# A change to a kernel

A Trainium2 kernel in raw Bass. Each change is traced through the code before it is run; then its result is given, and at the end why.

## The inputs

From the reference program:

~~~python
D_MODEL = 2048
BATCH = 1
SEQ = 256
DEPTH = 2
HEAD_DIM = 128
ATTN_WIDTH = D_MODEL // 2
N_Q_HEADS = ATTN_WIDTH // HEAD_DIM
N_KV_HEADS = max(1, N_Q_HEADS // 4)
GQA_GROUP = N_Q_HEADS // N_KV_HEADS
KV_WIDTH = N_KV_HEADS * HEAD_DIM
WINDOW = 128
BLOCK = 128
GMLP_WIDTH = D_MODEL - ATTN_WIDTH
GMLP_HEAD_DIM = 128
N_GMLP_HEADS = GMLP_WIDTH // GMLP_HEAD_DIM
CHUNK = 128
IN_WIDTH = ATTN_WIDTH + 2 * KV_WIDTH + 2 * GMLP_WIDTH
D_FF = 5632
CONV_WIDTH = 3
ROPE_THETA = 10000.0
EPS = 1e-6
MASK_VALUE = -1e30
DEPTH_2 = 1
CTX_LEN = 256
GRID_W = 64
N_MOD = 6
D_MIX = D_MODEL
HY_W = D_MIX // 2
HY_GROUPS = 8
HY_ORDER = 2
HY_PROJ = (HY_ORDER + 1) * HY_W
HY_CONV = 3
HY_POS_EMB = 33
HY_FILT_H = 64
HY_TARGET = 1e-2
HY_FAST = 0.3
HY_SLOW = 1.5
SSD_W = D_MIX - HY_W
SSD_HEADDIM = 64
SSD_HEADS = SSD_W // SSD_HEADDIM
SSD_GROUPS = 2
SSD_HPG = SSD_HEADS // SSD_GROUPS
SSD_STATE = 128
SSD_CONV = 3
SSD_CHUNK = 128
SSD_XBC = SSD_W + 2 * SSD_GROUPS * SSD_STATE
def setup_inputs(seed=0):
    out = dict(first_inputs(seed))
    for name, value in second_inputs(seed + 1).items():
        if name != "x":
            out[name + "_2"] = value
    return out
def setup_inputs(seed=0):
    import zlib
    import numpy as np
    out = dict(_drawn_inputs(seed))
    spreads = {}
    factors = {'norm1_g': 3.058,
     'q_norm_g': 8.0,
     'k_norm_g': 8.0,
     'sink': 8.0,
     'sgu_ln_g': 8.0,
     'sgu_ln_b': 8.0,
     'b_s': 7.067,
     'attn_out_g': 5.664,
     'sgu_out_g': 5.943,
     'norm2_g': 5.311,
     'conv_b': 8.0,
     'ctx_2': 6.403,
     'c_ctx_2': 8.0,
     'norm1_w_2': 11.172,
     'hy_conv_b_2': 37.171,
     'filt_freq_2': 2.672,
     'hy_norm_w_2': 56.856,
     'ssd_conv_b_2': 64.0,
     'ssd_d_2': 64.0,
     'ssd_norm_w_2': 56.0,
     'norm2_w_2': 11.215}
    for name, (base, spread) in spreads.items():
        noise = np.random.default_rng([zlib.crc32(name.encode()), seed]).standard_normal(out[name].shape)
        drawn = base * np.exp(spread * noise) if base else spread * noise
        out[name] = jnp.asarray(drawn.astype(out[name].dtype))
    for name, factor in factors.items():
        out[name] = (out[name] * factor).astype(out[name].dtype)
    return out
~~~

## The kernel

This version passes the check below. Parts that the changes do not touch are left out, as marked.

~~~python
import math
import numpy as np
D, TOK, TT, P = 2048, 256, 2, 128
KT = D // P
CH = 512
NS = 4
HD, NQ, NKV = 128, 8, 2
DFF = 5632
FT = DFF // P
NPAIR = DFF // CH
EPS = 1e-6
HYW = SSW = 1024
HY_EMB, HY_HID = 33, 64
NH, PH = 16, 64
# ... lines 15 to 46 left out
def program(nc, t, out):
# ... lines 48 to 52 left out
    ds = bass.ds
# ... lines 54 to 60 left out
    def sbt(name, shape, dtype=F32, at=None):
        return sb(name, shape, dtype, at)[0]
# ... lines 63 to 65 left out
        r, at = sb(f"w_raw{s}", [P, 4, CH])
# ... lines 67 to 69 left out
        r, at = sb(f"w_hi{s}", [P, 4, CH], F32R)
# ... lines 71 to 176 left out
    at = lambda kb: U + int(kb * 1024)
# ... lines 178 to 193 left out
    xs = [sbt(f"xs_{n}", [P, TT, SSW], at=at(88 + 8 * i)) for i, n in enumerate(("x", "ctx"))]
    zg = sbt("zg", [P, TT, SSW], at=at(96))
    states = sbt("states", [P, 2, SSW], at=at(104))
    bcT = sbt("bcT", [P, 4, TOK], at=at(48))
    b_ctx = sbt("b_ctx", [P, TT, TOK], at=at(52))
    dtn = [sbt(f"dt_{n}", [P, 4, 32], at=at(54 + i / 2)) for i, n in enumerate(
        ("raw", "abs", "exp", "w", "w2", "series", "relu", "dt", "da", "cum", "wc"))]
    dt_raw, dt_abs, dt_exp, dt_w, dt_w2, dt_q, dt_relu, dt_v, dt_da, dt_cum, dt_wc = dtn
    dt_T = sbt("dt_T", [32, 2, TOK], at=at(48))
# ... lines 203 to 210 stand in the diff
    flt_decay = sbt("flt_decay", [P, TT, FC], at=at(104))
    flt_w = sbt("flt_w", [HY_HID, 2, FC], at=at(106))
    flt_b = [sbt(f"flt_b{i}", [P, FC], at=at((108, 111)[i])) for i in range(2)]
    flt_r = sbt("flt_r", [P, FC], at=at(110))
    Yf = [[sbt(f"Yf{c}{i}", [P, TT, CH], at=at(32 + 8 * c + 4 * i)) for i in range(2)] for c in range(2)]
    Yt = [sbt(f"Yt{i}", [P, TT, CH], at=at(48 + 4 * i)) for i in range(2)]
# ... lines 217 to 233 left out
    masks = sbt("masks_sb", [P, 5, P], at=at_cos)
# ... lines 235 to 237 left out
    ps = lambda n: nc.alloc_psum_tensor(n, [P, CH], F32)
    acc = [[ps(f"acc{p}{i}") for i in range(TT)] for p in range(2)]
    tb = [ps(f"turn{i}") for i in range(2)]
    side = [ps("side0"), ps("side1")]
    sem = nc.alloc_semaphore
# ... lines 243 to 247 left out
    t_full = [sem(f"t_full{b}") for b in range(2)]
    t_free = [sem(f"t_free{b}") for b in range(2)]
# ... lines 250 to 265 left out
    staged2, params2, ctx_in, ssd_in, filt_in = sem("staged2"), sem("params2"), sem("ctx_in"), sem("ssd_in"), sem("filt_in")
    idft_in, fnorm_in, x_up = sem("idft_in"), sem("fnorm_in"), sem("x_up")
    dft_in, flt_in, flt_taps, k_made, k_stored, k_in = (sem(n) for n in ("dft_in", "flt_in", "flt_taps", "k_made", "k_stored", "k_in0"))
    k_in = [k_in, sem("k_in1")]
    mt_used, y_done = sem("mt_used"), sem("y_done")
    diag_s, part2_hi, part2_lo = sem("diag_s"), sem("part2_hi"), sem("part2_lo")
# ... lines 272 to 278 stand in the diff
    sin_arg, sin_s, spec_s = sem("sin_arg"), sem("sin_s"), sem("spec_s")
    yf_s, conv_s, gdiag_s = sem("yf_s"), sem("conv_s"), sem("gdiag_s")
    n2_s = sem("n2_s")
    hid_hi, hid_sq, hid_lo, final_s = sem("hid_hi"), sem("hid_sq"), sem("hid_lo"), sem("final_s")
    rows_done, gained_s, final_a = sem("rows_done"), sem("gained_s"), sem("final_a")
# ... lines 284 to 291 left out
    def spread(after, first):
        order = []
        for n in range(11):
            order.append(f"p{n}")
            if n in after:
                order.append(f"a{first + after.index(n)}")
        return order
    def halves(slots, first):
        return {i: (first + k // 2, k % 2) for k, i in enumerate(slots)}
# ... lines 301 to 307 left out
    ADA_BLOCK, ADA_GATE = 18, 20
    ADA_BOTH = 8
    UP_L = len(UP_ORDER)
    PRODUCT_AT, ADA_AT, UP_AT, at_ = {}, {}, [], 0
    for l in range(2):
        for stage, orders in (("in", IN_ORDER), ("o", O_ORDER), ("up", None), ("dn", DN_ORDER)):
# ... lines 314 to 335 left out
    UL = U_UP + 4 * NPAIR
# ... lines 337 to 354 left out
        count, last = {"in": (4, 7), "o": (16, 1), "dn": (DN, 4)}[stage]
# ... lines 356 to 362 left out
    def val(engine, v):
        return v if isinstance(v, int) else engine.snap(v)
# ... lines 365 to 411 left out
    ADA2 = {FIRST[j] + 2: (ADA_BLOCK + (j - SHARED) // 4, (j - SHARED) % 4) for j in range(SHARED, 12)}
    def pieces_of(j):
        return [(FIRST[j] + i, q) for i, q in enumerate([0] if j == DT else range(4) if j < SHARED else (0, 1, None, 2, 3))]
    def ring(n, q=0):
        return n % NS, q * (MLP_L // NS) + (R2 + n // NS)
    def numbered(names, first):
        return {n: (i % 2, first + i // 2) for i, n in enumerate(names)}
# ... lines 419 to 425 left out
    order = ["tab", "tab2", "f1", "f2"] + [("ctx", i) for i in range(8)]
    order += [("nm", 0)] + [("x", i) for i in range(6)] + [("nm", 1), ("x", 6), ("x", 7), ("nm", 2)]
    NM_AHEAD = {("F", 0, "c"): 3, ("B", 0, "c"): 4, ("F", 1, "c"): 5, ("B", 1, "c"): 6, ("F", 2, "x"): 7}
    for n in list(range(3)) + list(HY_CH):
        streams = "xc" if n < 3 else "x"
        for way, units in (("F", lambda s: tiles_of((n, s)) // 2), ("B", lambda s: back_units((n, s)))):
            for s in streams:
# ... lines 433 to 439 stand in the diff
    UNITS = numbered(order, UL + 2)
    assert len(order) % 2 == 0
    MLP_U = UL + 2 + len(order) // 2
    uses = [[], []]
    for n in range(SHARED):
# ... lines 445 to 451 left out
    for z, pairs in enumerate(Z_PAIRS):
        for m, p in enumerate(pairs):
            if p < 2:
                uses[p].append(("Z", z, m))
    for c in range(4):
        uses[c % 2].append(("out", c))
    USES = {u: (p, counts[p] + i) for p in range(2) for i, u in enumerate(uses[p])}
    MLP_A = [counts[p] + len(uses[p]) for p in range(2)]
    side_uses = [[], []]
    for b in range(2):
        for s in range(8):
            side_uses[b] += [("h", s), ("dft", s)]
        side_uses[b] += (["cum"], ["dt"])[b] + [("state", d) for d in range(2)] + ([("ada", ADA_BLOCK), ("ada", ADA_BLOCK + 1)], [])[b] + ["CB"] + [("off", g, i) for g in range(2) for i in range(TT)]
        side_uses[b] += [("conv", o, c) for o in range(2) for c in range(2)]
        side_uses[b] += (["root"], [])[b]
    SIDE = [{u: k for k, u in enumerate(side_uses[b])} for b in range(2)]
    def z_banks(z, m):
        p = Z_PAIRS[z][m]
        return acc[p] if p < 2 else [tb[UNITS["z", z, i][0]] for i in range(TT)]
    hid_banks = [[*acc[0], *acc[1]], [*tb, *side]]
    sum_banks, SUM_AT = [tb, acc[0], acc[1]], [1, 2, 1, 0]
# ... lines 473 to 483 left out
    def table_rows(l):
# ... lines 485 to 488 left out
        pairs.append((staged[r0:r0 + 8, 0], t["b_s"][ds(l, 1)].rearrange("o h p -> (o h) p")))
# ... lines 490 to 496 left out
    def _(sp):
        def piece(src, s, r, n=4):
# ... lines 499 to 507 left out
        for dst, src in table_rows(0)[5:]:
            sp.dma_start(dst, src).then_inc(staged_in, 16)
        x_chunk(0)
        def stage_tables(l):
            for b in range(2):
                sp.wait_ge(t_full[b], unit(l - 1, U_TAB + b)[1])
            for dst, src in table_rows(l):
                sp.dma_start(dst, src).then_inc(staged_in, 16)
        def stage_tables2():
            for b in range(2):
                sp.wait_ge(t_full[b], unit(1, U_TAB + b)[1])
# ... lines 519 to 525 left out
        for l in range(2):
            def ada_load(a):
                piece(rows(w_ada2, a % 4 * CH, 4, (l * ADA_LAYER + a // 4) * CH), *place(ADA_AT[l, a]))
            for c, col in enumerate(IN_COLS):
# ... lines 530 to 541 left out
                if c == 0:
                    for dst, src in (
                        (gqk[:, 0], t["q_norm_g"][ds(l, 1)]), (gqk[:, 1], t["k_norm_g"][ds(l, 1)]),
                    ):
                        sp.dma_start(dst, src.rearrange("o (h d) -> o h d", h=2).to_broadcast([P, 2, 64])).then_inc(params, 16)
                    for dst, name, n in ((sink, "sink", NQ), (ln_g, "sgu_ln_g", 1024), (ln_b, "sgu_ln_b", 1024)):
                        sp.dma_start(dst[:], t[name][ds(l, 1)].to_broadcast([P, n])).then_inc(params, 16)
                    sp.dma_start(ws_raw[:], t["w_s"][ds(l, 1)].rearrange("o h p q -> p (o h) q")).then_inc(params, 16)
# ... lines 550 to 568 left out
            for c in range(4):
# ... lines 570 to 578 left out
                if (l, c) == (1, 2):
                    for u in ("tab", "tab2"):
                        sp.wait_ge(t_free[UNITS[u][0]], UNITS[u][1] + 1)
                    sp.dma_start(dft[:], t["dft"]).then_inc(dft_in, 16)
                    sp.dma_start(fdft[:], t["fdft"]).then_inc(dft_in, 16)
                    sp.dma_start(masks[:], t["masks"]).then_inc(dft_in, 16)
# ... lines 585 to 596 left out
        sp.dma_start(dt_b[:], t["dt_bias_2"].rearrange("o d h -> o (d h)").to_broadcast([P, 32])).then_inc(params2, 16)
        sp.dma_start(a_log[:], t["a_log_2"].rearrange("o d h -> o (d h)").to_broadcast([P, 32])).then_inc(params2, 16)
        sp.dma_start(d_res[:], t["ssd_d_2"].to_broadcast([P, NH])).then_inc(params2, 16)
        def filter_load(s):
# ... lines 601 to 605 left out
            sp.dma_start(flt_b[s % 2][:], t["hy_bias_2"][:, o, ch].to_broadcast([P, FC])).then_inc(flt_in, 16)
# ... lines 607 to 618 left out
        for j, (col, _, _) in enumerate(CHUNKS):
# ... lines 620 to 700 left out
    def _(act_):
# ... lines 702 to 706 left out
        def gained_hi(l, u0, n, col, dst):
            for i in range(n // 2):
                b, k = unit(l, u0 + i)
                act_.wait_ge(t_full[b], k)
                for j in range(2):
                    kt = 2 * i + j
                    nc.scalar.activation(dst(kt), tb[b][:, j * TOK:(j + 1) * TOK], ACT.Copy,
                                         scale=table[:, col + kt:col + kt + 1]).then_inc(part_hi, 1)
# ... lines 715 to 764 left out
        for r0, n, src in ((0, 16, t["c_2"][0]), (16, 16, t["c_ctx_2"])):
# ... lines 766 to 768 left out
        for dst, src in table_rows(0)[:5]:
# ... lines 770 to 778 left out
        for l in range(2):
# ... lines 780 to 783 left out
            def exponentials(g):
                act_.wait_ge(smax, l * 2 + g + 1)
                for i in range(TT):
                    for h in range(4):
                        nc.scalar.activation(scores[g][:, i, h], scores[g][:, i, h], ACT.Exp,
                                             bias=neg_max[:, g, i, h:h + 1], accum_out=sums[:, g, i, h:h + 1])
# ... lines 790 to 877 left out
            def centre(j, c):
                tk = l * (UL // 2) + j * 2 + (U_UP // 2 + 2 + c)
                for u in range(2):
                    act_.wait_ge(t_full[u], tk)
                    if c == 0 and u == 0:
                        act_.wait_ge(act_s, l * NPAIR + j + 1)
                    for f in range(2 * u, 2 * u + 2):
                        at = j * 4 + (44 * c + f)
                        nc.scalar.activation(cv[c][:, f], tb[u][:, (f % 2) * TOK:(f % 2 + 1) * TOK], ACT.Identity,
                                             scale=table[:, ds(at + (T_CW + 88), 1)], bias=table[:, ds(at + T_CB, 1)]).then_inc(conv_id, 1)
            def gate_values(sl, r):
                act_.wait_ge(w_free[sl][1], r + 1)
                for k in range(TT):
                    nc.scalar.activation(y[1][:, k], acc[l][k][:], ACT.Copy, scale=x_rstd[:, k:k + 1]).then_inc(acc_free[l], 1)
            def up_pair(j, before, off, rb, i, q0, total):
# ... lines 893 to 910 left out
                for k in range(TT):
                    nc.scalar.activation(y[0][:, k], acc[1 - l][k][:], ACT.Copy, scale=x_rstd[:, k:k + 1]).then_inc(acc_free[1 - l], 1)
# ... lines 913 to 921 left out
            def act_hi(i):
                ks = slice(4 * DN_KT[i], 4 * DN_KT[i] + 4)
                nc.scalar.activation(ah[:, ks], act[:, ks], ACT.Copy).then_inc(ah_s, 1)
# ... lines 925 to 953 left out
        def split_hi2(n, q=0):
            s, r = ring(n, q)
            for h in range(2):
                act_.wait_ge(w_loaded[s][h], r * 16)
                v = (lambda w: dt_view(w, h)) if n == FIRST[DT] else lambda w: w[:, 2 * h:2 * h + 2]
                nc.scalar.activation(v(hi[s]), v(raw[s]), ACT.Copy).then_inc(w_hi[s][h], 1)
# ... lines 960 to 963 left out
        def centre2(n, s):
            cv_ = conv_buffers(n, s)[1]
            for u in range(tiles_of((n, s)) // 2):
                b, k = UNITS["F", n, s, u]
                act_.wait_ge(t_full[b], k)
                for f in range(2 * u, 2 * u + 2):
                    v = CHUNKS[n][1] + f
                    a = nc.scalar.activation(cv_[:, f], tb[b][:, (f % 2) * TOK:(f % 2 + 1) * TOK], ACT.Identity,
                                             scale=table2[:, V_CW + 36 + v:V_CW + 37 + v], bias=table2[:, V_CB + v:V_CB + v + 1])
                a.then_inc(conv2_mid, 1)
        def back2(n, s):
            for i in range(back_units((n, s))):
                b, k = UNITS["B", n, s, i]
                act_.wait_ge(t_full[b], k)
                if (n, s) == (2, "c"):
                    nc.scalar.activation(b_ctx[:].rearrange("p t n -> p (t n)"), tb[b][:], ACT.Silu).then_inc(t_free[b], 1)
                else:
                    nc.scalar.activation(conv_dest(n, s, i), tb[b][:], ACT.Silu if n < 3 else ACT.Copy).then_inc(t_free[b], 1)
        split_hi2(2)
        act_.wait_ge(rstd, 18)
        nc.scalar.activation(x_n[:, 0], x_sb[:, 0], ACT.Copy, scale=x_rstd[:, 0:1]).then_inc(xn_ready, 1)
        split_hi2(3)
        whole_features([("x", i) for i in range(8)], in_f, in_h)
        for j in range(12):
            for n, s in pieces_of(j):
# ... lines 989 to 998 left out
                if (j, s) == (SHARED, 1):
                    for u in range(2):
                        b, k = UNITS["F", 2, "x", u]
                        act_.wait_ge(t_free[b], k + 1)
                    nc.scalar.activation(bcT[:], cvB[0][:], ACT.Silu).then_inc(bc_s, 1)
                if (j, s) == (SHARED, 2):
                    act_.wait_ge(params2, 48)
                    nc.scalar.activation(a_log[:], a_log[:], ACT.Exp)
                    act_.wait_ge(dt_abs_s, 1)
                    nc.scalar.activation(dt_exp[:], dt_abs[:], ACT.Exp, scale=-1.0).then_inc(dt_exp_s, 1)
                if (j, s) == (SHARED, 3):
# ... lines 1010 to 1016 stand in the diff
                        nc.scalar.activation(states[:, s // 2, g * CH:(g + 1) * CH], side[g][:], ACT.Copy).then_inc(side_free[g], 1)
            sl, r = ring(pieces_of(j)[-1][0])
            if j == DT:
                p, _ = USES["in", DT, "c"]
                act_.wait_ge(dt_ctx_s, 1)
                nc.scalar.activation(dt_T[:, 1], acc[p][0][0:32, 0:TOK], ACT.Copy).then_inc(acc_free[p], 1)
                p, _ = USES["in", DT, "x"]
                act_.wait_ge(w_free[sl][1], r + 1)
                nc.scalar.activation(dt_T[:, 0], acc[p][0][0:32, 0:TOK], ACT.Copy).then_inc(acc_free[p], 1)
                continue
            act_.wait_ge(w_free[sl][1], r + 1)
            for st_ in ("xc" if j < SHARED else "x"):
                p, k = USES["in", j, st_]
                for i in range(TT):
                    if j >= SHARED + 6:
                        o = (j - SHARED - 6) * CH
                        a = nc.scalar.activation(zg[:, i, o:o + CH], acc[p][i][:], ACT.Silu)
                    else:
# ... lines 1035 to 1050 stand in the diff
            a.then_inc(gdiag_s, 1)
        gate_diagonal(0)
        gate_diagonal(1)
        for i in range(4):
            b, k = UNITS["g", i]
            act_.wait_ge(t_full[b], k)
            nc.scalar.activation(g_rows[0][:, i * CH:(i + 1) * CH], tb[b][:], ACT.Copy).then_inc(t_free[b], 1)
# ... lines 1058 to 1064 left out
        for name, kt0, col in (("ssd", 8, V_SSD), ("hy", 0, V_HY)):
# ... lines 1066 to 1068 left out
            for i in range(4):
                b, k = UNITS[name, i]
                act_.wait_ge(t_full[b], k)
# ... lines 1072 to 1079 left out
        def scaled_chunk(c):
            for u in (2 * c, 2 * c + 1):
                b, k = UNITS["n2", u]
                act_.wait_ge(t_full[b], k)
# ... lines 1084 to 1100 left out
        def hidden(q, last):
            kq = q * 4 if last else act_.snap(q * 4)
            for n in range(32):
                if not (last and n >= 30):
                    s, r = ring(mlp_product(n + 2), q)
                    for h in range(2):
                        act_.wait_ge(w_loaded[s][h], r * 16)
                        nc.scalar.activation(hi[s][:, 2 * h:2 * h + 2], raw[s][:, 2 * h:2 * h + 2], ACT.Copy).then_inc(w_hi[s][h], 1)
                if n % NS == 1 and 1 <= n // NS <= 4:
                    c = n // NS - 1
                    for u in range(2):
                        if u == 0:
                            act_.wait_ge(hid_sq, kq + (c + 1))
                        nc.scalar.activation(hid_h[:, 4 * c + 2 * u:4 * c + 2 * u + 2].rearrange("p k n -> p (k n)"), y2[c % 2][:, u], ACT.Copy).then_inc(hid_hi, 1)
# ... lines 1115 to 1122 left out
                if n == MLP_ROWS:
                    act_.wait_ge(gate_full, q + 1)
                    nc.scalar.activation(g_rows[1][:, ds(q * CH, CH)], side[1][:], ACT.Copy).then_inc(gate_rows, 1)
# ... lines 1126 to 1128 left out
        for i in range(TT):
# ... lines 1130 to 1133 left out
            for c in range((3, 2)[i]):
                ch = slice(c * CH, (c + 1) * CH)
                nc.scalar.activation(x_g[:, i, ch], x_g[:, i, ch], ACT.Copy, scale=x_rstd[:, i:i + 1]).then_inc(final_a, 1)
# ... lines 1137 to 1140 left out
    def _(dve):
        def split_lo(s, r, n=4):
            for h in range(2):
                ks = slice(2 * h, min(2 * h + 2, n))
                dve.wait_ge(w_hi[s][h], r)
                nc.vector.tensor_tensor(lo[s][:, ks], raw[s][:, ks], hi[s][:, ks].bitcast(F32), ALU.subtract).then_inc(w_lo[s][h], 1)
# ... lines 1147 to 1163 left out
        def modulate(i, both):
            dve.wait_ge(ada_post, i + 1)
            if both:
                nc.vector.tensor_tensor(mod[:, ds(i * 4, 4)], side[0][:, 0:8].rearrange("p (f c) -> p f c", c=2),
                                        b_ada[:, ds(i * 4, 4)].unsqueeze(2).to_broadcast([P, 4, 2]), ALU.add).then_inc(ada_mod, 1)
            else:
                nc.vector.tensor_tensor(mod[:, ds(i * 4, 4), 0], side[0][:, 0:4], b_ada[:, ds(i * 4, 4)], ALU.add).then_inc(ada_mod, 1)
        def add_to_x(l, stage, c, n):
# ... lines 1172 to 1174 left out
            for i in range(TT):
                at = x_sb[:, i, ds(c * CH, CH)]
                nc.vector.tensor_tensor(at, at, acc[p][i][:], ALU.add).then_inc(acc_free[p], 1)
        nc.vector.memset(cond_rows[:], 0.0).then_inc(first_clear, 1)
        nc.vector.memset(staged[:], 0.0).then_inc(staged_clear, 1)
        for s in range(NS):
            for h in range(2):
                dve.sem_inc(w_free[s][h], 1)
        for s in (*acc_free, *t_free, act_s, ada_mod, gate_rows):
            dve.sem_inc(s, 1)
        dve.wait_ge(t_full[1], 1)
# ... lines 1186 to 1236 left out
        def ada(l, a, half):
# ... lines 1238 to 1259 left out
        for l in range(2):
# ... lines 1261 to 1267 left out
            def head_sums(heads, n, at, scale, bias):
                ss = head_ss[:, at:at + TT * n]
                nc.vector.tensor_tensor(squares[:, :, 0:n], qk[:, :, heads:heads + n], qk[:, :, heads:heads + n], ALU.mult)
                dve.drain()
                nc.vector.tensor_reduce(ss.rearrange("p (t h) -> p t h", t=TT), squares[:, :, 0:n], X_AXIS, ALU.add)
                dve.drain()
                return nc.vector.tensor_scalar(ss, ss, scale, bias, ALU.mult, ALU.add)
# ... lines 1275 to 1570 left out
        def step_logs():
# ... lines 1572 to 1589 left out
            nc.vector.scalar_tensor_tensor(dt_da[:], dt_v[:], -1.0, a_log[:].unsqueeze(1).to_broadcast([P, 4, 32]), ALU.mult, ALU.mult).then_inc(da_s, 1)
# ... lines 1591 to 1598 left out
        def filter_taps(s):
            for b in range(2):
                dve.wait_ge(side_full[b], SIDE[b]["h", s] + 1)
            two = lambda b: side[b][:].rearrange("p (t n) -> p t n", t=TT)
            nc.vector.tensor_tensor(flt_h0[:], two(0), flt_decay[:], ALU.mult).then_inc(side_free[0], 1)
            nc.vector.scalar_tensor_tensor(flt_q[:, 0], two(1)[:, 0], not_first[:], flt_decay[:, 0], ALU.mult, ALU.mult)
            nc.vector.tensor_tensor(flt_q[:, 1], two(1)[:, 1], flt_decay[:, 1], ALU.mult).then_inc(side_free[1], 1)
# ... lines 1606 to 1616 left out
        def filter_spectrum(s):
            b, k = UNITS["nm", s]
            dve.wait_ge(t_full[b], k)
# ... lines 1620 to 1623 left out
            for m, dst in enumerate((flt_q, flt_h0)):
                dve.wait_ge(side_full[m], SIDE[m]["dft", s] + 1)
                nc.vector.tensor_tensor(dst[:], side[m][:].rearrange("p (t n) -> p t n", t=TT),
                                        flt_r[:].unsqueeze(1).to_broadcast([P, TT, FC]), ALU.mult).then_inc(side_free[m], 1)
# ... lines 1628 to 1641 left out
        for i in range(8):
# ... lines 1643 to 1647 left out
            nc.vector.tensor_tensor(in_l[:, two], in_f[:, two], in_h[:, two].bitcast(F32), ALU.subtract).then_inc(part2_lo, 1)
        dve.sem_inc(mt_used, 2)
        def last_modulation(i):
            dve.wait_ge(side_full[0], SIDE[0]["ada", i] + 1)
            nc.vector.tensor_tensor(mod[:, 4 * i:4 * i + 4, 0], side[0][:, 0:4], b_ada[:, 4 * i:4 * i + 4], ALU.add).then_inc(side_free[0], 1)
        for j in range(12):
            for n, s in pieces_of(j):
                if n > 0:
                    filter_first(n)
                if n + 2 in ADA2:
                    i, q = ADA2[n + 2]
                    sl, r = ring(n + 2)
                    for h in range(2):
                        dve.wait_ge(w_loaded[sl][h], r * 16)
                        c_sums(ada_last[i - ADA_BLOCK], raw[sl][:, 2 * h:2 * h + 2], 4 * q + 2 * h, 2).then_inc(w_hi[sl][h], 1)
                        dve.drain().then_inc(w_lo[sl][h], 1)
                        dve.sem_inc(w_free[sl][h], 1)
# ... lines 1665 to 1685 left out
                if (j, s) == (SHARED + 1, 3):
                    dve.wait_ge(side_free[0], SIDE[0]["cum"] + 1)
                    nc.vector.tensor_tensor(dt_wc[:, 0:2], dt_cum[:, 2:4], dt_v[:, 2:4], ALU.mult)
                    dve.drain()
                    for d in range(2):
                        nc.vector.tensor_tensor(by_head(xw[d]), by_head(xs[1]), per_head(dt_wc[:, 0:2, d * NH:(d + 1) * NH]), ALU.mult).then_inc(xw_s, 1)
                if (j, s) == (11, 1):
                    b, k = UNITS["B", 9, "x", 1]
                    dve.wait_ge(t_free[b], k + 1)
                    for d in range(2):
                        nc.vector.tensor_tensor(by_head(xdt[d]), by_head(xs[0]), per_head(dt_v[:, 0:2, d * NH:(d + 1) * NH]), ALU.mult)
                    nc.vector.tensor_tensor(by_head(xs[0]), by_head(xs[0]),
                                            d_res[:].unsqueeze(1).to_broadcast([P, TT, NH]).unsqueeze(3).to_broadcast([P, TT, NH, PH]), ALU.mult)
        last_modulation(ADA_BLOCK + 1)
        block_scales((2,))
        LE, GT, ONES, LT, GE = range(5)
        for g in range(2):
            dve.wait_ge(side_full[g], SIDE[g]["CB"] + 1)
            for d, blocks in enumerate((((0, 0, LE), (0, 1, None), (1, 1, LE)), ((1, 0, None), (1, 1, GE), (0, 0, GE)))):
                for n, (si, li, m) in enumerate(blocks):
                    o = cbm[:, g, d, n * P:(n + 1) * P]
                    src = side[g][:, si * TOK + li * P:si * TOK + (li + 1) * P]
                    if m is None:
                        a = nc.vector.tensor_copy(o, src)
# ... lines 1710 to 1738 stand in the diff
                for d in range(2):
                    dve.wait_ge(side_full[d], SIDE[d]["off", g, i] + 1)
                    nc.vector.tensor_tensor(off_t[d][:].rearrange("p (h w) -> p h w", w=PH), side[d][:].rearrange("p (h w) -> p h w", w=PH),
                                            dt_cum[:, i, d * NH + 8 * g:d * NH + 8 * g + 8].unsqueeze(2).to_broadcast([P, 8, PH]), ALU.mult).then_inc(side_free[d], 1)
                for d in range(2):
                    dve.drain()
                    nc.vector.tensor_tensor(xs[0][:, i, ch], xs[0][:, i, ch], off_t[d][:], ALU.add)
                dve.drain()
                dve.wait_ge(y_done, g + 1)
                a = nc.vector.tensor_tensor(xs[0][:, i, ch], xs[0][:, i, ch], acc[g][i][:], ALU.add)
# ... lines 1749 to 1751 left out
        def spectra(z):
            o, c = z // 2, z % 2
            ch = slice(c * CH, (c + 1) * CH)
            for m in range(2):
                for ft in range(TT):
                    src = z_banks(z, m)[ft]
                    if Z_PAIRS[z][m] == 2:
                        b, k = UNITS["z", z, ft]
                        dve.wait_ge(t_full[b], k)
# ... lines 1761 to 1764 left out
                    if Z_PAIRS[z][m] == 2:
                        a.then_inc(t_free[UNITS["z", z, ft][0]], 1)
# ... lines 1767 to 1772 left out
        def convolved(z):
            o, c = z // 2, z % 2
            ch = slice(c * CH, (c + 1) * CH)
            for i in range(TT):
                dve.wait_ge(side_full[i], SIDE[i]["conv", o, c] + 1)
                nc.vector.tensor_tensor(hy[0][:, i, ch], side[i][:], hy[1 + o][:, i, ch], ALU.mult).then_inc(side_free[i], 1)
            dve.drain().then_inc(conv_s, 1)
        def mix_low(m):
            name, kt0, col = (("ssd", 8, V_SSD), ("hy", 0, V_HY))[m]
# ... lines 1782 to 1796 left out
        nc.vector.tensor_tensor(y_groups, y_groups, rstd2[:, 0, 0:4].unsqueeze(2).to_broadcast([P, 4, CH]), ALU.mult).then_inc(mix_s, 1)
# ... lines 1798 to 1813 left out
        nc.vector.tensor_tensor(z_groups, z_groups, rstd2[:, 1].unsqueeze(2).to_broadcast([P, 16, P]), ALU.mult).then_inc(mix_s, 1)
# ... lines 1815 to 1841 left out
        dve.wait_ge(side_full[0], SIDE[0]["root"] + 1)
        for i in range(8):
            two = n2_f[:, 2 * i:2 * i + 2]
            nc.vector.tensor_tensor(two, two, side[0][:, 0:TOK].unsqueeze(1).to_broadcast([P, 2, TOK]), ALU.mult).then_inc(n2_s, 1)
# ... lines 1846 to 1848 left out
        def hidden(q, last):
            hq = 8 * q if last else dve.snap(q * 8)
            for n in range(32):
                if not (last and n >= 30):
                    s, r = ring(mlp_product(n + 2), q)
                    for h in range(2):
                        ks = slice(2 * h, 2 * h + 2)
                        dve.wait_ge(w_hi[s][h], r)
                        nc.vector.tensor_tensor(lo[s][:, ks], raw[s][:, ks], hi[s][:, ks].bitcast(F32), ALU.subtract).then_inc(w_lo[s][h], 1)
                if n % NS == 1 and 1 <= n // NS <= 4:
                    c = n // NS - 1
                    for u in range(2):
                        dve.wait_ge(hid_hi, hq + (2 * c + u + 1))
                        two = slice(4 * c + 2 * u, 4 * c + 2 * u + 2)
                        nc.vector.tensor_tensor(hid_l[:, two].rearrange("p k n -> p (k n)"), y2[c % 2][:, u],
                                                hid_h[:, two].rearrange("p k n -> p (k n)").bitcast(F32), ALU.subtract).then_inc(hid_lo, 1)
                if n % NS == 3:
# ... lines 1866 to 1879 left out
                    else:
# ... lines 1881 to 1884 left out
                        for f in range(4):
                            part = y2[p][:, f // 2, f % 2 * TOK:(f % 2 + 1) * TOK]
# ... lines 1887 to 1930 left out
    def _(pe):
# ... lines 1932 to 1960 left out
        def fill(u):
            b, k = UNITS[u]
            pe.wait_ge(t_free[b], k)
            return b
# ... lines 1965 to 1992 left out
        for l in range(2):
# ... lines 1994 to 2142 left out
            for c in range(4):
                p = take_acc("dn", c)
                for i in range(DN):
# ... lines 2146 to 2162 left out
                    if (l, c) == (1, 2) and i in (3, 6):
# ... lines 2164 to 2170 left out
                        last.then_inc(t_full[b], 1)
# ... lines 2172 to 2194 left out
        def product_features(n, k0, banks, q):
            s, r = ring(n, q)
            for k in range(4):
# ... lines 2198 to 2200 left out
                for f in range(4):
                    cols = slice(f * P, (f + 1) * P)
                    both = banks[f][:].rearrange("p (a n) -> p a n", a=2)
                    own = banks[f][:, 0:TOK]
# ... lines 2205 to 2227 left out
        def turn_dt():
# ... lines 2229 to 2231 left out
            for m in range(2):
                for i in range(TT):
                    at_ = 32 * (2 * m + i)
                    last = nc.tensor.transpose(o[:, at_:at_ + 32], dt_T[:, m, i * P:(i + 1) * P], ident[0:32, 0:32])
            last.then_inc(side_full[1], 1)
        def take(use):
            p, k = USES[use]
            pe.wait_ge(acc_free[p], k)
            return p
# ... lines 2241 to 2246 left out
        def fill_side(b, use):
            k = SIDE[b][use]
            if k > 0:
                pe.wait_ge(side_free[b], k)
            return side[b]
# ... lines 2252 to 2268 left out
        LE, GT, ONES, LT, GE = range(5)
        def running_sums():
            o = fill_side(0, "cum")
            pe.wait_ge(da_s, 1)
            for m in range(2):
                near = ((LE, GE), (GT, LT))[m]
                for i in range(TT):
                    for d in range(2):
                        at_ = 64 * m + 32 * i + NH * d
                        other = (i == 1) == ((m == 0) == (d == 0))
                        col = lambda k: dt_da[:, 2 * m + k, d * NH:(d + 1) * NH]
# ... lines 2280 to 2285 stand in the diff
            for g in range(2):
                o = fill_side(g, ("state", d))
                for i in range(TT):
                    last = nc.tensor.matmul(o[:], b_ctx[:, i, g * P:(g + 1) * P], xw[d][:, i, g * CH:(g + 1) * CH], start=(i == 0), stop=(i == 1))
                last.then_inc(side_full[g], 1)
        def last_total(i):
            sl, r = ring(max(n for n in ADA2 if ADA2[n][0] == i))
            o = fill_side(0, ("ada", i))
            pe.wait_ge(w_free[sl][1], r + 1)
            for f in range(4):
                last = nc.tensor.matmul(o[:, f:f + 1], ada_last[i - ADA_BLOCK][:, f * P:(f + 1) * P], one[:], start=True, stop=True)
            last.then_inc(side_full[0], 1)
        def filter_visit(slot):
            if slot in FLT_A:
# ... lines 2300 to 2303 left out
                for d in range(2):
                    o = fill_side(d, ("h", s))
                    for tt in range(TT):
                        last = nc.tensor.matmul(o[:, tt * FC:(tt + 1) * FC], hdn[1][:, tt * P:(tt + 1) * P], flt_w[:, d], start=True, stop=True)
                    last.then_inc(side_full[d], 1)
            if slot in FLT_B:
# ... lines 2310 to 2314 left out
                last.then_inc(t_full[b], 1)
                for m, src in enumerate((flt_sum, flt_dif)):
# ... lines 2317 to 2319 left out
                    last.then_inc(side_full[m], 1)
        pe.wait_ge(dft_in, 48)
        for j in range(12):
# ... lines 2323 to 2334 left out
            for n, s in pieces_of(j):
# ... lines 2336 to 2350 left out
                if (j, s) == (SHARED + 4, 1):
                    last_total(ADA_BLOCK)
# ... lines 2353 to 2363 left out
                    end_states(s // 2)
        last_total(ADA_BLOCK + 1)
        pe.wait_ge(bc_s, 1)
        for g in range(2):
            o = fill_side(g, "CB")
# ... lines 2369 to 2409 stand in the diff
                    o = fill_side(d, ("off", g, i))
                    nc.tensor.matmul(o[:], bcT[:, 2 + g, i * P:(i + 1) * P], states[:, d, g * CH:(g + 1) * CH], start=True, stop=True).then_inc(side_full[d], 1)
        def spread_gate(i):
            b = fill(("g", i))
            pe.wait_ge(gdiag_s, i + 1)
            for f in range(4):
                last = nc.tensor.matmul(tb[b][:, f * P:(f + 1) * P], masks[:, ONES], g_diags[i % 2][:, f], start=True, stop=True)
            last.then_inc(t_full[b], 1)
        def transform(z, m):
# ... lines 2419 to 2421 left out
            if Z_PAIRS[z][m] < 2:
                take(("Z", z, m))
            else:
                for i in range(TT):
                    fill(("z", z, i))
            for ft in range(TT):
                for tt in range(TT):
                    last = nc.tensor.matmul(z_banks(z, m)[ft][:], dft[:, m, tt, ft * P:(ft + 1) * P], hy[0][:, tt, c * CH:(c + 1) * CH], start=(tt == 0), stop=(tt == 1))
                if Z_PAIRS[z][m] == 2:
                    last.then_inc(t_full[UNITS["z", z, ft][0]], 1)
                else:
                    last.then_inc(spec_s, 1)
        def inverse(z):
            o, c = z // 2, z % 2
            pe.wait_ge(yf_s, z + 1)
            for i in range(TT):
# ... lines 2438 to 2441 left out
                last.then_inc(side_full[i], 1)
# ... lines 2443 to 2486 left out
        last.then_inc(side_full[0], 1)
# ... lines 2488 to 2564 left out
~~~

## The check

Each version is built for the chip and then run in the instruction-level simulator with its race detector on. The run must end, and the outputs must be finite and agree with the reference within bounds. A version can fail by a data race, a semaphore race, a deadlock, NaN or inf, wrong values, a read of memory that it has not written, or a refusal by the build. The simulator fills memory that was never written with NaN and refuses most reads of bytes that still belong to an earlier tile.

## Change 1, to the kernel above

~~~diff
--- before.py
+++ after.py
@@ -203,8 +203,8 @@
     xw = [sbt(f"xw{i}", [P, TT, SSW], at=at(72 + 8 * i)) for i in range(2)]
     xdt = [sbt(f"xdt{i}", [P, TT, SSW], at=at(32 + 8 * i)) for i in range(2)]
     off_t = [sbt(f"off_t{i}", [P, CH], at=at(60 + 2 * i)) for i in range(2)]
-    dlh = [sbt(f"dlh{i}", [P, 2, 3 * P], at=at(3 * i)) for i in range(2)]
-    decays = [sbt(f"decays{i}", [P, 2, 3 * P], at=at(6 + 3 * i)) for i in range(2)]
+    dt_cs = sbt("dt_cs", [P, 96], at=at(59.5))
+    decays = [sbt(f"decays{i}", [P, 2, 3 * P], at=at(3 * i)) for i in range(4)]
     cbm = sbt("cbm", [P, 2, 2, 3 * P], at=at(12))
     FC = 256
     flt_h0, flt_q, flt_sum, flt_dif = (sbt(n, [P, TT, FC], at=at(80 + 2 * i)) for i, n in enumerate(("flt_h0", "flt_q", "flt_sum", "flt_dif")))
@@ -272,7 +272,7 @@
     conv2_mid, bc_s = sem("conv2_mid"), sem("bc_s")
     dt_ctx_s = sem("dt_ctx_s")
     dt_abs_s, dt_exp_s, da_s, cum_s = sem("dt_abs_s"), sem("dt_exp_s"), sem("da_s"), sem("cum_s")
-    xw_s, dlh_s, mt_s = sem("xw_s"), sem("dlh_s"), sem("mt_s")
+    xw_s, capped_s, mt_s = sem("xw_s"), sem("capped_s"), sem("mt_s")
     side_full = [sem(f"side_full{b}") for b in range(2)]
     side_free = [sem(f"side_free{b}") for b in range(2)]
     gate2_s, ssd_sq, mix_s = sem("gate2_s"), sem("ssd_sq"), sem("mix_s")
@@ -433,7 +433,7 @@
                 if (way, n, s) in NM_AHEAD:
                     order.append(("nm", NM_AHEAD[way, n, s]))
                 order += [(way, n, s, u) for u in range(units(s))]
-    order += [("E", h, d) for h in range(NH) for d in range(2)]
+    order += [("E", h) for h in range(NH)]
     order += [("g", i) for i in range(4)]
     order += [("z", 1, i) for i in range(TT)] + [("ssd", i) for i in range(4)] + [("z", 2, i) for i in range(TT)]
     order += [("hy", i) for i in range(4)] + [("n2", i) for i in range(8)]
@@ -1010,7 +1010,8 @@
                     back2(2, "c")
                 if (j, s) == (SHARED + 1, 1):
                     act_.wait_ge(side_full[0], SIDE[0]["cum"] + 1)
-                    nc.scalar.activation(dt_cum[:].rearrange("p t h -> p (t h)"), side[0][:, 0:P], ACT.Exp).then_inc(side_free[0], 1)
+                    nc.scalar.activation(dt_cum[:].rearrange("p t h -> p (t h)"), side[0][:, 0:P], ACT.Exp)
+                    nc.scalar.activation(dt_cs[:], side[0][:, P:P + 96], ACT.Copy).then_inc(side_free[0], 1)
                 if j == SHARED + 2 and s % 2 == 1:
                     for g in range(2):
                         act_.wait_ge(side_full[g], SIDE[g]["state", s // 2] + 1)
@@ -1035,16 +1036,25 @@
                         cols = 256 if (j, st_) == (2, "c") else CH
                         a = nc.scalar.activation(conv_buffers(j, st_)[0][:, i, 0:cols], acc[p][i][:, 0:cols], ACT.Copy)
                 a.then_inc(acc_free[p], 1)
-        for g in range(2):
-            with act_.Fori(0, 4) as hp:
-                for m in range(2):
-                    h = act_.snap(hp * 2 + (8 * g + m))
-                    for d in range(2):
-                        b, k = UNITS["E", 0, d]
-                        if d == 0:
-                            act_.wait_ge(mt_used, h + 1)
-                        act_.wait_ge(t_full[b], h + k)
-                        nc.scalar.activation(decays[m][:, d], tb[b][:, 0:3 * P], ACT.Exp).then_inc(t_free[b], 1)
+        def head_decays(h):
+            b, k = UNITS["E", h]
+            w, e = decays[h % 4], tb[b]
+            act_.wait_ge(t_full[b], k)
+            if h >= 4:
+                act_.wait_ge(mt_used, h - 1)
+            for i in range(TT):
+                nc.scalar.activation(w[:, 1, (2 - i) * P:(3 - i) * P], e[:, (2 + i) * P:(3 + i) * P], ACT.Relu, scale=-1.0,
+                                     bias=dt_cs[:, 32 + NH * i + h:33 + NH * i + h])
+            nc.scalar.activation(w[:, 0, P:2 * P], e[:, P:2 * P], ACT.Exp, bias=dt_cs[:, 64 + h:65 + h])
+            nc.scalar.activation(w[:, 1, 0:P], e[:, 2 * P:3 * P], ACT.Exp, bias=dt_cs[:, 80 + h:81 + h])
+            act_.drain()
+            nc.scalar.activation(w[:, 1, P:], w[:, 1, P:], ACT.Exp, scale=-1.0)
+            act_.wait_ge(capped_s, h + 1)
+            own = w[:, 0].rearrange("p (n q) -> p n q", n=3)[:, 0:3:2]
+            nc.scalar.activation(own, own, ACT.Exp).then_inc(t_free[b], 1)
+        act_.drain()
+        for h in range(NH):
+            head_decays(h)
         def gate_diagonal(i):
             for f in range(4):
                 a = nc.scalar.activation(g_diags[i % 2][:, f], ident[:], ACT.Copy, scale=mod[:, 32 + 4 * i + f, 0:1])
@@ -1710,29 +1720,26 @@
                     else:
                         a = nc.vector.tensor_tensor(o, src, masks[:, m], ALU.mult)
             a.then_inc(side_free[g], 1)
-        def head_steps(h, m):
-            step = lambda i, d: dt_da[:, i, ds(h + d * NH, 1)]
-            nc.vector.tensor_scalar(dlh[m][:, 0, 0:P], masks[:, GT], step(0, 0), None, ALU.mult)
-            nc.vector.tensor_scalar(dlh[m][:, 0, P:], masks[:, GT:ONES + 1].rearrange("p m q -> p (m q)"), step(1, 0), None, ALU.mult)
-            nc.vector.tensor_scalar(dlh[m][:, 1, 0:P], masks[:, LT], step(1, 1), None, ALU.mult)
-            nc.vector.tensor_scalar(dlh[m][:, 1, P:], masks[:, ONES:LT + 1].rearrange("p m q -> p (m q)"), step(0, 1), None, ALU.mult).then_inc(dlh_s, 1)
-        def head_products(h, g, m):
-            for d in range(2):
-                b, k = UNITS["E", 0, d]
-                dve.wait_ge(t_free[b], h + (k + 1))
-            nc.vector.tensor_tensor(decays[m][:], decays[m][:], cbm[:, g], ALU.mult).then_inc(mt_s, 1)
-        head_steps(0, 0)
-        for g in range(2):
-            dve.drain()
-            with dve.Fori(0, 4 - g) as hp:
-                head_steps(dve.snap(hp * 2 + (8 * g + 1)), 1)
-                head_products(dve.snap(hp * 2 + 8 * g), g, 0)
-                head_steps(dve.snap(hp * 2 + (8 * g + 2)), 0)
-                head_products(dve.snap(hp * 2 + (8 * g + 1)), g, 1)
-            if g == 1:
-                head_steps(NH - 1, 1)
-                head_products(NH - 2, g, 0)
-                head_products(NH - 1, g, 1)
+        def head_capped(h):
+            b, k = UNITS["E", h]
+            dve.wait_ge(t_full[b], k)
+            if h >= 4:
+                dve.wait_ge(mt_used, h - 1)
+            for i in range(TT):
+                a = nc.vector.tensor_scalar(decays[h % 4][:, 0, 2 * i * P:(2 * i + 1) * P], tb[b][:, i * P:(i + 1) * P],
+                                            dt_cs[:, NH * i + h:NH * i + h + 1], 0.0, ALU.subtract, ALU.min)
+            a.then_inc(capped_s, 1)
+        def head_products(h):
+            b, k = UNITS["E", h]
+            dve.wait_ge(t_free[b], k + 1)
+            nc.vector.tensor_tensor(decays[h % 4][:], decays[h % 4][:], cbm[:, h // 8], ALU.mult).then_inc(mt_s, 1)
+        dve.drain()
+        head_capped(0)
+        head_capped(1)
+        for h in range(NH):
+            head_products(h)
+            if h + 2 < NH:
+                head_capped(h + 2)
         for g in range(2):
             for i in range(TT):
                 ch = slice(g * CH, (g + 1) * CH)
@@ -2280,6 +2287,9 @@
                         last = nc.tensor.matmul(o[:, at_:at_ + NH], masks[:, near[d]], col(i), start=True, stop=not other)
                         if other:
                             last = nc.tensor.matmul(o[:, at_:at_ + NH], masks[:, ONES], col(1 - i), start=False, stop=True)
+            for d in range(2):
+                for at_, m, i in ((32 * d, (LE, GE)[d], 0), (32 * d + NH, (LE, GE)[d], 1), (64 + NH * d, (GT, LT)[d], d)):
+                    last = nc.tensor.matmul(o[:, P + at_:P + at_ + NH], masks[:, m], dt_da[:, i, d * NH:(d + 1) * NH], start=True, stop=True)
             last.then_inc(side_full[0], 1)
         def end_states(d):
             pe.wait_ge(xw_s, d + 1)
@@ -2369,41 +2379,32 @@
             for i in range(TT):
                 last = nc.tensor.matmul(o[:, i * TOK:(i + 1) * TOK], bcT[:, g, i * P:(i + 1) * P], bcT[:, 2 + g], start=True, stop=True)
             last.then_inc(side_full[g], 1)
-        def head_sums(h, m):
-            pe.wait_ge(dlh_s, h + 1)
+        def head_sums(h):
+            b = fill(("E", h))
             for d in range(2):
-                b, k = UNITS["E", 0, d]
-                pe.wait_ge(t_free[b], h + k)
-                near, w = (LE, GE)[d], dlh[m]
-                own = ((0, 0), (2 * P, P)) if d == 0 else ((P, 0), (2 * P, 2 * P))
-                across = P if d == 0 else 0
-                for at_, l0 in own:
-                    nc.tensor.matmul(tb[b][:, at_:at_ + P], w[:, d, l0:l0 + P], masks[:, near], start=True, stop=True)
-                part = 2 * P if d == 0 else P
-                nc.tensor.matmul(tb[b][:, across:across + P], w[:, d, 0:P], masks[:, ONES], start=True, stop=False)
-                last = nc.tensor.matmul(tb[b][:, across:across + P], w[:, d, part:part + P], masks[:, near], start=False, stop=True)
-                last.then_inc(t_full[b], 1)
-        def head_outputs(h, g, m, at_):
+                for i in range(TT):
+                    step = dt_da[:, i, d * NH + h:d * NH + h + 1].to_broadcast([P, P])
+                    last = nc.tensor.matmul(tb[b][:, (2 * d + i) * P:(2 * d + i + 1) * P], step, masks[:, (LE, GE)[d]], start=True, stop=True)
+            last.then_inc(t_full[b], 1)
+        def head_outputs(h):
+            g, at_ = h // 8, h % 8 * PH
             pe.wait_ge(mt_s, h + 1)
-            blk = lambda d, n: decays[m][:, d, n * P:(n + 1) * P]
-            val = lambda d, i: xdt[d][:, i, ds(at_ + g * CH, PH)]
+            blk = lambda d, n: decays[h % 4][:, d, n * P:(n + 1) * P]
+            val = lambda d, i: xdt[d][:, i, g * CH + at_:g * CH + at_ + PH]
             for i, terms in enumerate((((0, 0, 0), (1, 0, 1), (1, 2, 0)), ((0, 1, 0), (0, 2, 1), (1, 1, 1)))):
                 for n, (d, blk_n, src) in enumerate(terms):
-                    last = nc.tensor.matmul(acc[g][i][:, ds(at_, PH)], blk(d, blk_n), val(d, src), start=(n == 0), stop=(n == 2))
+                    last = nc.tensor.matmul(acc[g][i][:, at_:at_ + PH], blk(d, blk_n), val(d, src), start=(n == 0), stop=(n == 2))
             last.then_inc(mt_used, 1)
-        head_sums(0, 0)
-        for g in range(2):
-            take(("y", g))
-            with pe.Fori(0, 4 - g) as hp:
-                head_sums(pe.snap(hp * 2 + (8 * g + 1)), 1)
-                head_outputs(pe.snap(hp * 2 + 8 * g), g, 0, pe.snap(hp * (2 * PH)))
-                head_sums(pe.snap(hp * 2 + (8 * g + 2)), 0)
-                head_outputs(pe.snap(hp * 2 + (8 * g + 1)), g, 1, pe.snap(hp * (2 * PH) + PH))
-            if g == 1:
-                head_sums(NH - 1, 1)
-                head_outputs(NH - 2, g, 0, 6 * PH)
-                head_outputs(NH - 1, g, 1, 7 * PH)
-            nc.tensor.sem_inc(y_done, 1)
+        head_sums(0)
+        head_sums(1)
+        for h in range(NH):
+            if h % 8 == 0:
+                take(("y", h // 8))
+            if h + 2 < NH:
+                head_sums(h + 2)
+            head_outputs(h)
+            if h % 8 == 7:
+                nc.tensor.sem_inc(y_done, 1)
         for g in range(2):
             for i in range(TT):
                 for d in range(2):
~~~

### Trace

1. The hunks in order.
- Buffers: `dlh` goes, `dt_cs` [P,96] arrives at 59.5, and `decays` becomes four tiles at 0, 3, 6 and 9.
- Semaphores: `dlh_s` becomes `capped_s`.
- Units: 32 `("E",h,d)` become 16 `("E",h)`.
- ACT at (SHARED+1,1): a second read of `side[0]`, columns 128..223, into `dt_cs`.
- ACT loop: `head_decays`, with six activations per head.
- DVE: `head_capped` and a new `head_products`.
- PE `running_sums`: six more matmuls into `side[0]`.
- PE: new `head_sums` and `head_outputs`, unrolled.

2. Space. One `decays` tile is 2*384*4 = 3072 bytes, so the four fill 0..12 KiB exactly and `cbm` starts at 12. The eleven dt tiles are 512 bytes each, from 54 to 59.5. `dt_cs` takes 384 bytes, ending at 59.875, before `off_t` at 60. Other tenants of 59.5 lie in lines left out. The span 0..12 was already used by `dlh` and `decays`.

3. Does the unit renumbering keep its parity? `numbered` gives bank i % 2. Sixteen fewer entries keep the parity of every later unit and keep `len(order) % 2 == 0`. `MLP_U` is computed from the length, so it follows. Each E unit gets one `t_full` increment from the last matmul and one `t_free` increment from the last Exp, which is what `fill` expects.

4. Arithmetic of `dt_cs`. With `masks[:, LE]` as the stationary operand, the output at row s is the sum of a_k for k<=s. Columns 0 and 16 hold the forward prefix of blocks 0 and 1. Columns 32 and 48 hold the GE suffix of blocks 0 and 1. Columns 64 hold sum k>s of block 0 and columns 80 hold sum k<s of block 1. The steps `dt_da[:, i]`, i = 0, 1, are the ones the removed `step` used. The groups are single start/stop matmuls issued after earlier groups have ended, and 128+96 = 224 columns fit the bank.

5. Arithmetic of E. The step broadcast as `lhsT` makes every row equal. Columns 0..255 hold forward prefixes C0 and C1; columns 256..511 hold suffixes R0 and R1, filling one bank exactly.
- Forward blocks 0 and 2: min(C_i[l]-C_i[s], 0), then Exp. Where LE holds, the difference is nonpositive and equals the old sum.
- Forward block 1: exp(C1[l] + sum over k>s of block 0), at `w[:,0,P:2P]` with bias 64+h. This is the old `across` pair.
- Backward block 0: exp(R0[l] + sum over k<s of block 1), from `e[:,2P:3P]` with bias 80+h, matching `(1,0,None)`.
- Backward blocks 1 and 2: i=1 goes to P..2P from e[3P:4P] with bias 48+h; i=0 goes to 2P..3P with bias 32+h. Relu(R[s]-R[l]) then Exp with scale -1 gives exp(min(0, R[l]-R[s])), matching `(1,1,GE)` and `(0,0,GE)`.
Masked positions are capped at 1, so nothing overflows.

6. Are the operands legal? `tensor_scalar` takes one PSUM input, an SBUF pointer scalar and an immediate, and writes SBUF. The activations read fp32 PSUM with [P,1] biases. The matmul operands are fp32 in SBUF, and the zero step is along a free dimension, so the partition rule is kept. `own` is a [P,2,128] view with step 256.

7. Who writes `dt_cs` before it is read? The ACT Copy increments `side_free[0]`. DVE waits `side_free[0], SIDE[0]["cum"] + 1` at (SHARED+1,3), long before `head_capped(0)`. ACT itself has `act_.drain()` before the heads. The increment moved from the `dt_cum` Exp to the later Copy; ACT is strict FIFO, so it still covers both.

8. Reuse of `decays[h % 4]`. `mt_used` begins at 2. At h=4 both engines wait for 3, which `head_outputs(0)` delivers. At h=9 they wait for 8 = 2+6, meaning outputs 0..5 are done, and head 5 was the last user. At h=15 they wait for 14 = 2+12, outputs 0..11. The wait is exact each time. First trips follow `t_full` of E0 to E3, later than every input product on PE.

9. Within one head, DVE writes `[0,0:P]` and `[0,2P:3P]`, while ACT writes `[0,P:2P]` and plane 1: disjoint. ACT rewrites `own` only after `capped_s >= h+1`. The Relu results pass through `act_.drain()` before Exp reads them. `head_products(h)` waits `t_free` k+1, which comes from the last Exp. PE reads after `mt_s >= h+1`. PE refills the bank only after ACT released it, and ACT had waited for DVE's reads.

10. Can it hang? PE: sums 0 and 1, then sums 2 needs E0 released, needing only cap 0 and ACT. Output 0 needs product 0. DVE runs cap0, cap1, prod0, cap2, prod1, cap3, prod2, cap4. Cap4 needs sums 4, which needs E2 released, which needs cap2: already issued. It also needs output 0: prod0 is past. A middle trip: sums 8 needs E6 released, hence cap6, issued after prod4; prod4 needs E4 released, which cap4 allows; output 5 lies before sums 8 and needs prod5, which follows cap6. The last: output 15 needs prod15, and cap15 follows prod13. No cycle.

11. Removed waits. `dlh_s` also held PE behind DVE. PE now reads `dt_da`, covered by the earlier `pe.wait_ge(da_s, 1)`, and `masks`, covered by `dft_in`. `xdt` is reached behind `mt_s`. `y_done` is a sequencer increment, which the Trainium skill page on PSUM calls no completion signal; however DVE first waits the `off` matmul's `side_full`, issued after all outputs, and matmuls complete in program order.

12. Do ACT and DVE meet in one PSUM bank? Both wait only for `t_full[b]` of E h, then ACT reads `e` and DVE reads `tb[b]`. Nothing separates these reads. The PSUM page of the Trainium skill says reads against reads of two engines in a bank and quadrant collide on silicon. As a memory race there is none, since both only read. Printed passing code such as `gained_hi` and `centre` increments once per half bank, which would let DVE follow ACT inside one bank, but the DVE side is left out. Whether the simulator counts paired reads as a conflict stays open.

13. After the heads, `gate_diagonal` writes `g_diags` on ACT while PE may still read decays for heads 12..15. The address of `g_diags` is in lines left out. The old code had the same exposure at 6..12, though not at 0..6.

14. Weighing. Values, counts, reuse and progress all close. The one certain hazard is the paired PSUM read of step 12, a B if the detector treats read pairs as conflicts; the unseen `g_diags` placement is a lesser B. The riskiest new access is the shared read and in-place Exp of `own`, closed as data by `act_.wait_ge(capped_s, h + 1)`. The forecast leans to a pass, with B as the main alternative.

Verdict before the run: it passes the check (chance of passing: 63 in 100).

### Result

The version failed with a data race.

~~~text
PsumBankConflict: PSUM bank conflict (core 0): DVE READ(turn0) and the earlier Activation READ(turn0) both use PSUM bank 4, partitions 0-31, and nothing orders them: the earlier instruction is Activation instruction #1536 and engine DVE is only synchronized with Activation instructions through #1530.
Prior Instruction I-5150 : ACT Activation out=[dt.float32@decays0_194_set+384:[[768, 128], [1, 128]]] in=[dt.float32@turn0_set+256:[[512, 128], [1, 128]], dt.float32@dt_cs_193_set+80:[[96, 128], [1, 1]], 1, 0] func=ActivationFunctionType.Exp 
Current Instruction I-9669 : DVE TensorScalarPtr wait:S[t_full0]>=140 out=[dt.float32@decays0_194_set:[[768, 128], [1, 128]]] in=[dt.float32@turn0_set:[[512, 128], [1, 128]], dt.float32@dt_cs_193_set:[[96, 128], [1, 1]], 0] op0=AluOpType.subtract reverse0=False op1=AluOpType.min reverse1=False apply_transpose=False is_tensor_scalar_addr=False is_scalar_tensor_tensor=False is_tensor_tensor_scan=False negate_second_output=False 
~~~

## Trying a fix

Step 12 found it. `turn0` is bank 4; ACT #1536 is head 0's Exp from `turn0+256`, while DVE I-9669, the first `head_capped` read, waits only for `t_full0` and is synchronized through #1530. ACT's `capped_s` wait must precede all four PSUM activations, for every head.

~~~diff
--- before.py
+++ after.py
@@ -1041,4 +1041,5 @@
             w, e = decays[h % 4], tb[b]
             act_.wait_ge(t_full[b], k)
+            act_.wait_ge(capped_s, h + 1)
             if h >= 4:
                 act_.wait_ge(mt_used, h - 1)
@@ -1050,5 +1051,4 @@
             act_.drain()
             nc.scalar.activation(w[:, 1, P:], w[:, 1, P:], ACT.Exp, scale=-1.0)
-            act_.wait_ge(capped_s, h + 1)
             own = w[:, 0].rearrange("p (n q) -> p n q", n=3)[:, 0:3:2]
             nc.scalar.activation(own, own, ACT.Exp).then_inc(t_free[b], 1)
~~~

DVE's two reads now precede ACT's four in each head, and DVE's next read of that bank follows ACT's release and PE's refill. No count changes. No cycle appears: ACT already needed `capped_s` before its release, and each `head_capped(h)` is issued before the product that needs that release. The remaining risk is a fault not yet reached, such as `g_diags` lying over `decays` that PE still reads; its address is not printed. Chance of passing: 82 in 100.

The patched version passed the check.

The patched version passed, so no second fault showed in the simulator; it was not run on a chip. The patch cures the fault: ACT's four PSUM reads follow DVE's two in every head. It gives up their overlap within a head. The cause's "must precede" is too strong: DVE reading second, behind a count from ACT, or the two reading separate banks would also do.

## Why change 1 failed

The rule goes by bank and quadrant of 32 partitions, and both engines read all 128 partitions here, so different columns and read-only access excuse nothing. It comes from the message and from the PSUM page of the Trainium skill, which measured ScalarE read with VectorE read raising `PSUM_COLLISION` and mostly returning wrong data. Before the change only ACT read `tb` for these heads; DVE touched SBUF `decays`, after `t_free`. A chip would be harmed whenever the reads overlap (not run).

The trace in hindsight. Step 12 found the exact pair and the rule, then left it open: "Whether the simulator counts paired reads as a conflict stays open." Step 14 put a pass above it. The printed skill page already settled the rule for the chip, since it includes reads against reads. The check as printed names only "a data race", and the result shows that its detector reports such a pair as a failure. Step 12's sentence "As a memory race there is none, since both only read" used an address rule where a bank rule applies. Its "Both wait only for `t_full[b]`" holds for heads 0..3. From head 4 both also wait for `mt_used`, a count from PE that orders neither engine's reads against the other's. Its appeal to `gained_hi` and `centre` was no evidence, since the order of any DVE reader there was not established. Step 9 tested disjointness only for the `decays` outputs in SBUF, not for the two inputs in one bank. The counts in steps 3, 8 and 10 recount correctly.

Step 13 names one head too many. ACT's last `mt_used` wait covers outputs 0..11, but its wait for head 15's sums covers output 12 as well, because PE issues `head_sums(15)` after `head_outputs(12)` and matmuls complete in program order. Only the `decays` of heads 13..15 may still be read by PE then, which matters only if `g_diags` lies over them, and the patch does not change that. It passed the simulator, and the address of `g_diags` is not printed, so the worry was not what failed here.

To carry over. When a change lets two different engines access one PSUM bank in the same quadrant of 32 partitions, look for an order between the two accesses themselves, by one wait or by a chain of waits through another engine. A shared wait on the matmul's semaphore does not order the two accesses that follow it, and disjoint columns or read-only access do not excuse the pair.
